# A change to a kernel

A Trainium2 kernel in Tile. Each change is traced through the code before it is run; then its result is given, and at the end why.

## The inputs

From the reference program:

~~~python
D_MODEL = 1024
BATCH = 1
SEQ = 1024
DEPTH = 1
D_MIX = D_MODEL
W_A = D_MIX // 2
HA_HEAD_DIM = 128
HA_HEADS = W_A // HA_HEAD_DIM
W_B = D_MIX - W_A
HB_HEAD_DIM = 64
HB_HEADS = W_B // HB_HEAD_DIM
HGRN_CHUNK = 64
DECAY_LORA = max(32, int(round(1.8 * W_B ** 0.5 / 32)) * 32)
AAA_LORA = max(32, int(round(1.8 * W_B ** 0.5 / 32)) * 32)
GATE_LORA = max(32, int(round(0.6 * W_B ** 0.8 / 32)) * 32)
N_HGRN_COLS = 4 * W_A
N_RWKV_COLS = 3 * W_B + DECAY_LORA + AAA_LORA + GATE_LORA
D_IN_PROJ = N_HGRN_COLS + N_RWKV_COLS
D_FF = ((8 * D_MODEL // 3 + 255) // 256) * 256
NORM_EPS = 1e-6
RWKV_GN_EPS = 64e-5
L2_EPS = 1e-12
kernel_name = 'hybrid_hgrn2_rwkv7_macaron'
_first_inputs = setup_inputs
~~~

The reference program's inputs, by name, type and shape:

~~~text
x: float32 [1, 1024, 1024]
ffn1_norm: float32 [1, 1024]
ffn1_w_gate: float32 [1, 1024, 2816]
ffn1_w_up: float32 [1, 1024, 2816]
ffn1_w_down: float32 [1, 2816, 1024]
mix_norm: float32 [1, 1024]
w_in: float32 [1, 1024, 3744]
hgrn_lb_logits: float32 [2, 512]
hgrn_out_norm: float32 [1, 512]
rwkv_shift_mu: float32 [1, 1696]
rwkv_w0: float32 [1, 512]
rwkv_w2: float32 [1, 32, 512]
rwkv_a0: float32 [1, 512]
rwkv_a2: float32 [1, 32, 512]
rwkv_g2: float32 [1, 96, 512]
rwkv_k_k: float32 [1, 512]
rwkv_k_a: float32 [1, 512]
rwkv_r_k: float32 [1, 8, 64]
rwkv_gn_w: float32 [1, 512]
rwkv_gn_b: float32 [1, 512]
w_out: float32 [1, 1024, 1024]
ffn2_norm: float32 [1, 1024]
ffn2_w_gate: float32 [1, 1024, 2816]
ffn2_w_up: float32 [1, 1024, 2816]
ffn2_w_down: float32 [1, 2816, 1024]
final_norm: float32 [1024]
~~~

## The kernel

This version passes the check below.

~~~python
import math
from contextlib import ExitStack
from types import SimpleNamespace
import concourse.bass as bass
import concourse.tile as tile
from concourse import mybir
from concourse._compat import with_exitstack
F32 = mybir.dt.float32
F32R = mybir.dt.float32r
U8 = mybir.dt.uint8
AF = mybir.ActivationFunctionType
ALU = mybir.AluOpType
P = 128
D = 1024
KD = 8
T = 1024
TB = 512
NB = T // TB
NF = 22
GROUPS = ((0, 4), (4, 4), (8, 4), (12, 4), (16, 3), (19, 3))
EPS = 1e-6
GN_EPS = 64e-5
C = 64
H = C // 2
NC = TB // C
CW = math.exp(-0.5)
NLOW = 64
NG = 96
NTOK = 256
TOK_AT = 0
AHEAD = 6000
RMS_AT = 4
SOON = 20000
COLS = {}
_n = 0
for _name, _w in (("n1", 8), ("nm", 8), ("n2", 8), ("nf", 8), ("lg", 8), ("onorm", 4), ("mu", 14),
                  ("w0", 4), ("a0", 4), ("k_k", 4), ("k_a", 4), ("r_k", 4), ("gn_w", 4), ("gn_b", 4)):
    COLS[_name] = (_n, _n + _w)
    _n += _w
NCOL = _n
def f32(ap):
    return ap.bitcast(F32)
class Half:
    def __init__(self, hi, lo):
        self.hi, self.lo = hi, lo
    def __getitem__(self, idx):
        return Half(self.hi[idx], self.lo[idx])
def split(E, raw, hi, lo):
    nc = E.nc
    nc.scalar.copy(out=hi, in_=raw)
    nc.vector.tensor_tensor(out=lo, in0=raw, in1=f32(hi), op=ALU.subtract)
    return Half(hi, lo)
def load_piece(E, src):
    m = src.shape[1]
    with E.tc.high_priority(AHEAD):
        raw = E.wraw.tile([P, 512], F32, name="w_raw")
        E.nc.sync.dma_start(out=raw[:, :m], in_=src)
        hi = E.whl.tile([P, 512], F32R, name="w_hi")
        lo = E.whl.tile([P, 512], F32R, name="w_lo")
        return split(E, raw[:, :m], hi[:, :m], lo[:, :m])
def load_w(E, src, n):
    out = []
    for i in range(0, n, 4):
        m = min(4, n - i) * P
        w = load_piece(E, src[:, i * P:i * P + m])
        out += [w[:, c:c + P] for c in range(0, m, P)]
    return out
def mm3(E, ps, pairs, at=None, hook=None):
    n = len(pairs)
    for i, (w, x) in enumerate(pairs):
        if i == at:
            hook()
        E.nc.tensor.matmul(ps, w.hi, x.hi, start=(i == 0), stop=False)
        E.nc.tensor.matmul(ps, w.hi, x.lo, start=False, stop=False)
        E.nc.tensor.matmul(ps, w.lo, x.hi, start=False, stop=(i == n - 1))
def psum(E):
    name = E.idle.pop(0) if E.idle else "psf"
    return getattr(E, name).tile([P, TB], F32, name=name)
def mix_rows(E, out, w, x, tile):
    hi, lo = tile(F32R), tile(F32R)
    s = split(E, x, hi, lo)
    E.nc.tensor.matmul(out, w, s.lo, start=True, stop=False)
    E.nc.tensor.matmul(out, w, s.hi, start=False, stop=True)
def rsqrt(E, out, in_, n, eps):
    E.nc.scalar.activation(out=out, in_=in_, func=AF.Sqrt, scale=1.0 / n, bias=eps)
    E.nc.vector.reciprocal(out=out, in_=out)
def rsqrt_act(E, out, in_, n, eps):
    E.nc.scalar.activation(out=out, in_=in_, func=AF.Ln, scale=1.0 / n, bias=eps)
    E.nc.scalar.activation(out=out, in_=out, func=AF.Exp, scale=-0.5)
def square_sum(E, xs):
    nc = E.nc
    with E.tc.high_priority(AHEAD):
        acc = None
        for k in range(KD):
            s = E.ft.tile([P, TB], F32, name="ft")
            nc.scalar.activation(out=s, in_=xs[k], func=AF.Square)
            if acc is not None:
                nc.vector.tensor_tensor(out=s, in0=acc, in1=s, op=ALU.add)
            acc = s
        hi, lo = (E.ft.tile([P, TB], F32R, name="ft") for _ in range(2))
        return split(E, acc, hi, lo)
def rstd_of(E, xs):
    nc = E.nc
    s = square_sum(E, xs)
    ps = E.psf.tile([P, TB], F32, name="psf")
    nc.tensor.matmul(ps, E.ones_r, s.hi, start=True, stop=False)
    nc.tensor.matmul(ps, E.ones_r, s.lo, start=False, stop=True)
    r = E.rs.tile([P, TB], F32, name="rs")
    with E.tc.high_priority(AHEAD):
        rsqrt(E, r, ps, D, E.eps)
    return r
def gain_split(E, xs, g, r=None):
    nc = E.nc
    out = []
    with E.tc.high_priority(AHEAD):
        for k in range(KD):
            hi = E.hp.tile([P, TB], F32R, name="h_hi")
            lo = E.hp.tile([P, TB], F32R, name="h_lo")
            if r is not None:
                h = E.ft.tile([P, TB], F32, name="ft")
                nc.vector.scalar_tensor_tensor(out=h, in0=xs[k], scalar=g[:, k:k + 1], in1=r, op0=ALU.mult, op1=ALU.mult)
                out.append(split(E, h, hi, lo))
                continue
            nc.scalar.activation(out=hi, in_=xs[k], func=AF.Copy, scale=g[:, k:k + 1])
            nc.vector.scalar_tensor_tensor(out=lo, in0=xs[k], scalar=g[:, k:k + 1], in1=f32(hi), op0=ALU.mult, op1=ALU.subtract)
            out.append(Half(hi, lo))
    return out
def ffn(E, xs, g, wgu, wdn, r=None, finish=None):
    nc = E.nc
    normed = r is not None
    h = gain_split(E, xs, g, r)
    wait = bool(E.idle)
    def rms():
        nonlocal r
        r = rstd_of(E, xs)
    def product(f, j, *at):
        w = load_w(E, wgu[f, :, j, :], KD)
        p = psum(E)
        mm3(E, p, list(zip(w, h)), *at)
        return p
    def gate(pg, pu, half):
        with E.tc.high_priority(AHEAD):
            s = E.ft.tile([P, TB], F32, name="ft")
            if normed:
                nc.scalar.activation(out=s, in_=pg, func=AF.Silu)
            else:
                nc.vector.tensor_tensor(out=s, in0=pg, in1=r, op=ALU.mult)
                nc.scalar.activation(out=s, in_=s, func=AF.Silu)
                nc.vector.tensor_tensor(out=s, in0=s, in1=r, op=ALU.mult)
            if half:
                nc.vector.scalar_tensor_tensor(out=s, in0=pu, scalar=0.5, in1=s, op0=ALU.mult, op1=ALU.mult)
            else:
                nc.vector.tensor_tensor(out=s, in0=pu, in1=s, op=ALU.mult)
            hi = E.ap.tile([P, TB], F32R, name="a_hi")
            lo = E.ap.tile([P, TB], F32R, name="a_lo")
            return split(E, s, hi, lo)
    late = []
    for f0, nf in GROUPS:
        a = []
        last = finish and f0 + nf == NF
        if last:
            w_last = finish.weights(E, wdn, f0, nf)
        for f in range(f0, f0 + nf):
            if wait and f == 1:
                late.append(product(f, 0, RMS_AT, rms))
            else:
                late += [product(f, j) for j in range(len(late) % 2, 2)]
            if wait and f == 0:
                continue
            if r is None:
                rms()
            a.append(gate(*late[:2], last))
            if wait and f == 1:
                late.append(product(f, 1))
                a.append(gate(*late[2:], last))
            late = []
        if last:
            finish(E, xs, a, w_last)
            return
        if f0 + nf < NF:
            late.append(product(f0 + nf, 0))
        for d in range(KD):
            w = load_w(E, wdn[d, :, f0 * P:(f0 + nf) * P], nf)
            p = E.psf.tile([P, TB], F32, name="psf")
            mm3(E, p, list(zip(w, a)))
            with E.tc.high_priority(AHEAD):
                nc.vector.scalar_tensor_tensor(out=xs[d], in0=p, scalar=0.5, in1=xs[d], op0=ALU.mult, op1=ALU.add)
class Finish:
    def __init__(self, nf_row, out):
        self.nf_row, self.out = nf_row, out
    def weights(self, E, wdn, f0, nf):
        nc = E.nc
        self.gain = []
        for h in range(2):
            t = E.ev.tile([P, TB + 1], F32, name="ev")[:, 0:TB]
            nc.sync.dma_start(out=t, in_=self.nf_row[:, h * TB:(h + 1) * TB].broadcast_to([P, TB]))
            self.gain.append(t)
        w = []
        with E.tc.high_priority(AHEAD):
            for h in range(2):
                for f in range(f0, f0 + nf):
                    raw = E.wraw.tile([P, 512], F32, name="w_raw")
                    nc.sync.dma_start(out=raw.rearrange("p (d c) -> p d c", c=P), in_=wdn[4 * h:4 * h + 4, :, f * P:(f + 1) * P].rearrange("d p c -> p d c"))
                    w.append(split(E, raw, E.sh.tile([P, TB], F32R, name="sh"), E.sr.tile([P, TB + 1], F32R, name="sr")[:, 0:TB]))
        return [w[:nf], w[nf:]]
    def __call__(self, E, xs, a, w):
        nc = E.nc
        E.idle = ["hq", "hq", "rq", "rq", "ry"]
        for t in range(TB // P):
            tok = slice(t * P, (t + 1) * P)
            ss = E.rw.tile([P, 2], F32, name="ff")
            y = []
            for h in range(2):
                p = psum(E)
                for d in range(4):
                    nc.tensor.matmul(p[:, d * P:(d + 1) * P], xs[4 * h + d][:, tok], E.ident, start=(d == 0), stop=False, is_transpose=True)
                for i, (x, m) in enumerate(zip(a, w[h])):
                    nc.tensor.matmul(p, x.hi[:, tok], m.hi, start=False, stop=False)
                    nc.tensor.matmul(p, x.lo[:, tok], m.hi, start=False, stop=False)
                    nc.tensor.matmul(p, x.hi[:, tok], m.lo, start=False, stop=(i == len(a) - 1))
                sq = E.rs.tile([P, TB], F32, name="rs")
                nc.scalar.activation(out=sq, in_=p, func=AF.Square, accum_out=ss[:, h:h + 1])
                o = E.ft.tile([P, TB], F32, name="ft")
                nc.vector.tensor_tensor(out=o, in0=p, in1=self.gain[h], op=ALU.mult)
                y.append(o)
            r = E.rw.tile([P, 1], F32, name="gf")
            nc.vector.tensor_tensor(out=r, in0=ss[:, 0:1], in1=ss[:, 1:2], op=ALU.add)
            rsqrt(E, r, r, D, E.eps)
            nc.scalar.activation(out=y[0], in_=y[0], func=AF.Copy, scale=r)
            nc.vector.tensor_scalar(out=y[1], in0=y[1], scalar1=r, scalar2=None, op0=ALU.mult)
            for h, q in enumerate((nc.scalar, nc.sync)):
                q.dma_start(out=self.out[tok, h * TB:(h + 1) * TB], in_=y[h])
def stack3(E, dst, raw, o, moving):
    nc = E.nc
    hi, lo, x = dst[o:o + 32], dst[32 - o:64 - o], dst[64:96]
    nc.scalar.copy(out=hi, in_=raw)
    if moving:
        nc.vector.tensor_tensor(out=lo, in0=raw, in1=f32(hi), op=ALU.subtract)
        nc.scalar.copy(out=x, in_=raw)
    else:
        nc.scalar.copy(out=lo, in_=raw)
        nc.vector.tensor_tensor(out=x, in0=raw, in1=f32(hi), op=ALU.subtract)
def project_in(E, b, xs, g, win, wtok, midway):
    nc = E.nc
    tc = E.tc
    h = gain_split(E, xs, g)
    low = [E.rw.tile([96, TB], F32R, name=f"low{i}") for i in range(2)]
    lraw = E.sh.tile([P, TB], F32, name="sh")[0:NLOW]
    sgl = E.sr.tile([P, TB + 1], F32, name="sr")[0:NG, 0:TB]
    sg = [E.rw.tile([NG, TB], F32R, name=n) for n in ("sgh", "sgl")]
    pd = {"i": E.dram.tile([TB, 512], F32, name="pd_i")}
    def tokens(w_cols, n, banks, hooks={}):
        each = TB // P // len(banks)
        ps = [getattr(E, name).tile([P, TB], F32, name=name) for name in banks]
        ps = [p[:, i * n:(i + 1) * n] for p in ps for i in range(each)]
        for k in range(KD):
            if k in hooks:
                hooks[k]()
            w = load_piece(E, w_cols[:, k * n:(k + 1) * n])
            for t, p in enumerate(ps):
                x = h[k][:, t * P:(t + 1) * P]
                opens, closes = k == 0 and t % each == 0, k == KD - 1 and t % each == each - 1
                nc.tensor.matmul(p, x.hi, w.hi, start=opens, stop=False)
                nc.tensor.matmul(p, x.lo, w.hi, start=False, stop=False)
                nc.tensor.matmul(p, x.hi, w.lo, start=False, stop=closes)
        return ps
    def evacuate(p, t, c, dst):
        n = p.shape[1]
        e = E.ft.tile([P, TB], F32, name="ft")[:, 0:n]
        nc.scalar.activation(out=e, in_=p, func=AF.Copy, scale=rt[:, t:t + 1])
        nc.sync.dma_start(out=pd["i"][t * P:(t + 1) * P, dst:dst + n - c], in_=e[:, c:n])
        return e
    def rms():
        nonlocal r
        r = rstd_of(E, xs)
    def rms_of_tokens():
        p = E.psf.tile([P, TB], F32, name="psf")[:, 0:4]
        for t in range(4):
            nc.tensor.matmul(p[:, t:t + 1], r[:, t * P:(t + 1) * P], E.ident[:, 0:1], start=True, stop=True)
        with tc.high_priority(AHEAD):
            nc.vector.tensor_copy(out=rt, in_=p)
    r = None
    rt = E.rw.tile([P, 4], F32, name="rt")
    first = tokens(wtok[:, 0:KD * NTOK], NTOK, ("hq", "hq"))
    second = tokens(wtok[:, KD * NTOK:], 512 + NLOW + NG - NTOK, ("rq", "rq", "ry", "psf"), {TOK_AT: rms, TOK_AT + 4: rms_of_tokens})
    lows = [E.psf.tile([P, TB], F32, name="psf") for _ in range(2)]
    with tc.high_priority(AHEAD):
        for t, p in enumerate(first):
            e = evacuate(p, t, NLOW + NG, 0)
            for i in range(2):
                nc.tensor.transpose(lows[i][:, t * P:(t + 1) * P], e[:, i * P:(i + 1) * P], E.ident)
        for t, p in enumerate(second):
            evacuate(p, t, 0, NTOK - NLOW - NG)
    parts = (((lows[0][P - 32:P], 0, 32), (lows[1][0:32], 32, NLOW)), ((lows[0][0:NG], 0, NG),))
    for i, (dst, m) in enumerate(((lraw, NLOW), (sgl, NG))):
        with tc.high_priority(AHEAD):
            e = E.ev.tile([P, TB + 1], F32, name="ev")
            for p, o, z in parts[i]:
                nc.scalar.copy(out=e[o:z, 1:], in_=p)
            nc.gpsimd.tensor_copy(out=e[0:m, 0:1], in_=E.carry[0:m, b, 12 + i:13 + i])
            if b + 1 < NB:
                nc.gpsimd.tensor_copy(out=E.carry[0:m, b + 1, 12 + i:13 + i], in_=e[0:m, TB:TB + 1])
            shift(E, dst, e[0:m], 12 + i)
    with tc.high_priority(AHEAD):
        nc.scalar.activation(out=lraw[0:32], in_=lraw[0:32], func=AF.Tanh)
        nc.scalar.activation(out=sgl, in_=sgl, func=AF.Sigmoid)
        for i in range(2):
            stack3(E, low[i], lraw[32 * i:32 * i + 32], 32 * i, True)
        sg = split(E, sgl, *sg)
    order = [n + str(j) for j in range(4) for n in "rkv"] + [n + str(j) for j in range(4) for n in "fqg"]
    funcs = {"q": AF.Silu, "g": AF.Silu, "f": AF.Sigmoid}
    for ci, name in enumerate(order):
        p = psum(E)
        mm3(E, p, list(zip(load_w(E, win[ci], KD), h)))
        if ci == len(order) - 6:
            ahead = midway()
        with tc.high_priority(AHEAD):
            e = E.ev.tile([P, TB + 1], F32, name="ev")
            nc.vector.tensor_tensor(out=e[:, 0:TB], in0=p, in1=r, op=ALU.mult)
            if name[0] in funcs:
                nc.scalar.activation(out=e[:, 0:TB], in_=e[:, 0:TB], func=funcs[name[0]])
            if name[0] in "rkv" and b + 1 < NB:
                nc.gpsimd.tensor_copy(out=E.carry[:, b + 1, ci:ci + 1], in_=e[:, TB - 1:TB])
            pd[name] = E.dram.tile([P, TB], F32, name="pd_" + name)
            nc.sync.dma_start(out=pd[name], in_=e[:, 0:TB])
    return low, sg, pd, ahead
def shift(E, dst, e, i):
    m = e.shape[0]
    E.nc.scalar.activation(out=dst, in_=e[:, 1:TB + 1], func=AF.Copy, scale=E.mu1[0:m, i:i + 1])
    E.nc.vector.scalar_tensor_tensor(out=dst, in0=e[:, 0:TB], scalar=E.mu[0:m, i:i + 1], in1=dst, op0=ALU.mult, op1=ALU.add)
def chunks(t):
    return t.rearrange("p (c s) -> p c s", s=C)
def hgrn_head(E, hd, pd, o_dst):
    nc = E.nc
    V, A, PE = nc.vector, nc.scalar, nc.tensor
    s2 = lambda dt=F32: E.sh.tile([P, TB], dt, name="sh")
    t4 = lambda t: t.rearrange("p (t f) -> p t f", f=P)
    def load(n):
        t = s2()
        nc.sync.dma_start(out=t, in_=pd[n + str(hd)])
        return t
    b = load("f")
    V.tensor_scalar(out=b, in0=b, scalar1=E.lb1[:, hd:hd + 1], scalar2=E.lb[:, hd:hd + 1], op0=ALU.mult, op1=ALU.add)
    k = s2()
    V.tensor_scalar(out=k, in0=b, scalar1=-1.0, scalar2=1.0, op0=ALU.mult, op1=ALU.add)
    A.activation(out=b, in_=b, func=AF.Ln)
    lf = b
    b = s2()
    V.tensor_tensor_scan(out=b, data0=E.scanm, data1=lf, initial=0.0, op0=ALU.mult, op1=ALU.add)
    v = t4(s2())
    nc.sync.dma_start(out=v, in_=pd["i"].rearrange("(t p) c -> p t c", p=P)[:, :, hd * P:(hd + 1) * P])
    d = s2()
    V.tensor_tensor(out=chunks(d), in0=chunks(b), in1=chunks(b)[:, :, H:H + 1].broadcast_to([P, NC, C]), op=ALU.subtract)
    e1 = s2()
    A.activation(out=e1, in_=d, func=AF.Exp)
    A.activation(out=d, in_=d, func=AF.Exp, scale=-1.0)
    qs = load("q")
    V.tensor_tensor(out=e1, in0=qs, in1=e1, op=ALU.mult)
    V.tensor_tensor(out=d, in0=k, in1=d, op=ALU.mult)
    sp = E.hq.tile([P, 4, P], F32, name="hq")
    for c in range(NC):
        t = c // 2
        o = (c % 2) * C
        PE.matmul(sp[o:o + C, t, o + H:o + C], d[:, c * C:(c + 1) * C], e1[:, c * C + H:(c + 1) * C], start=True, stop=True)
        PE.matmul(sp[o:o + H, t, o:o + H], d[:, c * C:c * C + H], e1[:, c * C:c * C + H], start=True, stop=True)
    for o in (0, C):
        V.copy_predicated(E.sc[o:o + C, :, o + H:o + C], E.mask_a[o:o + C, :, H:C], sp[o:o + C, :, o + H:o + C])
        V.copy_predicated(E.sc[o:o + H, :, o:o + H], E.mask_a[o:o + H, :, 0:H], sp[o:o + H, :, o:o + H])
    two = lambda t: t.rearrange("p (t h s) -> p t h s", h=2, s=C)
    at_ref, at_end = two(b)[:, :, :, H:H + 1], two(b)[:, :, :, C - 1:C]
    gf = E.rw.tile([P, 4, 2, 1], F32, name="gf")
    ff = E.rw.tile([P, 4, 2, 1], F32, name="ff")
    dd = E.rw.tile([P, 4, 2, 1], F32, name="dd")
    wx = E.rw.tile([P, 4, 1], F32, name="wx")
    dec = E.rw.tile([P, 4, 1], F32, name="dec")
    V.tensor_tensor(out=ff, in0=at_end, in1=at_ref, op=ALU.subtract)
    A.activation(out=gf, in_=at_ref, func=AF.Exp)
    A.activation(out=ff, in_=ff, func=AF.Exp)
    A.activation(out=dd, in_=at_end, func=AF.Exp)
    V.tensor_tensor(out=wx, in0=ff[:, :, 0, :], in1=gf[:, :, 1, :], op=ALU.mult)
    V.tensor_tensor(out=dec, in0=dd[:, :, 0, :], in1=dd[:, :, 1, :], op=ALU.mult)
    V.tensor_tensor(out=ff[:, :, 0, :], in0=ff[:, :, 0, :], in1=dd[:, :, 1, :], op=ALU.mult)
    V.tensor_tensor(out=gf[:, :, 1, :], in0=gf[:, :, 1, :], in1=dd[:, :, 0, :], op=ALU.mult)
    q2 = b.rearrange("p (x t s) -> p x t s", x=2, s=C)[:, 0]
    V.tensor_tensor(out=q2, in0=two(e1)[:, :, 1, :], in1=wx.broadcast_to([P, 4, C]), op=ALU.mult)
    xp = E.hq.tile([P, 4, C], F32, name="hq")
    for t in range(4):
        PE.matmul(xp[0:C, t, :], two(d)[:, t, 0, :], q2[:, t, :], start=True, stop=True)
    A.copy(out=E.sc[0:C, :, C:P], in_=xp[0:C])
    V.tensor_tensor(out=chunks(d), in0=chunks(d), in1=ff.rearrange("p t h x -> p (t h) x").broadcast_to([P, NC, C]), op=ALU.mult)
    V.tensor_tensor(out=chunks(e1), in0=chunks(e1), in1=gf.rearrange("p t h x -> p (t h) x").broadcast_to([P, NC, C]), op=ALU.mult)
    kp = E.hq.tile([P, 4, P], F32, name="hq")
    for t in range(4):
        PE.transpose(kp[:, t, :], d[:, t * P:(t + 1) * P], E.ident)
    kt = t4(s2())
    A.copy(out=kt, in_=kp)
    S = t4(s2())
    V.tensor_copy(out=S[:, 0, :], in_=E.S[hd])
    up = E.hq.tile([P, 4, P], F32, name="hq")
    for t in range(4):
        PE.matmul(up[:, t, :], kt[:, t, :], v[:, t, :], start=True, stop=True)
    for t in range(4):
        V.scalar_tensor_tensor(out=S[:, t + 1, :] if t < 3 else E.S[hd], in0=S[:, t, :], scalar=dec[:, t, :],
                               in1=up[:, t, :], op0=ALU.mult, op1=ALU.add)
    o = E.hq.tile([P, TB], F32, name="hq")
    for t in range(4):
        PE.matmul(o[:, t * P:(t + 1) * P], v[:, t, :], E.sc[:, t, :], start=True, stop=False)
        PE.matmul(o[:, t * P:(t + 1) * P], S[:, t, :], e1[:, t * P:(t + 1) * P], start=False, stop=True)
    sq = s2()
    A.activation(out=sq, in_=o, func=AF.Square)
    ss = E.hq.tile([P, TB], F32, name="hq")
    mix_rows(E, ss, E.ones_r, sq, s2)
    rsqrt(E, sq, ss, P, E.eps)
    V.tensor_tensor(out=sq, in0=o, in1=sq, op=ALU.mult)
    gs = load("g")
    V.scalar_tensor_tensor(out=sq, in0=sq, scalar=E.onorm[:, hd:hd + 1], in1=gs, op0=ALU.mult, op1=ALU.mult)
    nc.sync.dma_start(out=o_dst, in_=sq)
def rwkv_pair(E, b, j, jj, pd, low, g):
    nc = E.nc
    V, A, PE = nc.vector, nc.scalar, nc.tensor
    s2 = lambda dt=F32: E.sr.tile([P, TB + 1], dt, name="sr")
    s3 = lambda dt: s2(dt)[:, 0:TB]
    tk = lambda t: t[:, 0:TB]
    col = lambda t: t[:, j:j + 1]
    def load(i):
        ci = 3 * j + i
        e = s2()
        nc.sync.dma_start(out=e[:, 1:], in_=pd["rkv"[i] + str(j)])
        nc.gpsimd.tensor_copy(out=e[:, 0:1], in_=E.carry[:, b, ci:ci + 1])
        t = s2()
        shift(E, tk(t), e, ci)
        return tk(t)
    zp = E.rq.tile([P, TB], F32, name="rq")
    PE.matmul(zp, E.w3[0][:, j * P:(j + 1) * P], low[0], start=True, stop=True)
    ap = E.rq.tile([P, TB], F32, name="rq")
    PE.matmul(ap, E.w3[1][:, j * P:(j + 1) * P], low[1], start=True, stop=True)
    sw = tk(s2())
    A.activation(out=sw, in_=zp, func=AF.Sigmoid, bias=col(E.w0))
    asg = tk(s2())
    A.activation(out=asg, in_=ap, func=AF.Sigmoid, bias=col(E.a0))
    kx = load(1)
    sq = tk(s2())
    A.activation(out=sq, in_=kx, func=AF.Square, scale=col(E.k_k))
    ss = E.rq.tile([P, TB], F32, name="rq")
    mix_rows(E, ss, E.bones_r, sq, s3)
    V.tensor_scalar(out=sq, in0=ss, scalar1=1e-24, scalar2=None, op0=ALU.max)
    A.activation(out=sq, in_=sq, func=AF.Sqrt)
    V.reciprocal(out=sq, in_=sq)
    kp = tk(s2())
    V.tensor_scalar(out=kp, in0=asg, scalar1=-1.0, scalar2=col(E.k_a), op0=ALU.add, op1=ALU.mult)
    V.scalar_tensor_tensor(out=kp, in0=kp, scalar=1.0, in1=kx, op0=ALU.add, op1=ALU.mult)
    V.scalar_tensor_tensor(out=kx, in0=kx, scalar=col(E.k_k), in1=sq, op0=ALU.mult, op1=ALU.mult)
    V.tensor_tensor(out=asg, in0=kx, in1=asg, op=ALU.mult)
    cs = sq
    V.tensor_tensor_scan(out=cs, data0=E.scanm, data1=sw, initial=0.0, op0=ALU.mult, op1=ALU.add)
    A.activation(out=sw, in_=cs, func=AF.Exp, scale=-CW)
    V.scalar_tensor_tensor(out=g.ra[:, jj, :, 1, 1:C], in0=chunks(kx)[:, :, 1:C], scalar=-1.0, in1=chunks(sw)[:, :, 0:C - 1], op0=ALU.mult, op1=ALU.mult)
    V.tensor_scalar(out=g.ra[:, jj, :, 1, 0:1], in0=chunks(kx)[:, :, 0:1], scalar1=-1.0, scalar2=None, op0=ALU.mult)
    A.activation(out=cs, in_=cs, func=AF.Exp, scale=CW)
    V.tensor_copy(out=g.wc[:, jj, :], in_=chunks(sw)[:, :, C - 1])
    bk = E.t4.tile([P, NC, 2, C], F32, name="t4")
    V.tensor_tensor(out=bk[:, :, 1, :], in0=chunks(asg), in1=chunks(cs), op=ALU.mult)
    V.tensor_tensor(out=bk[:, :, 0, :], in0=chunks(kp), in1=chunks(cs), op=ALU.mult)
    r = load(0)
    V.tensor_tensor(out=g.ra[:, jj, :, 0, :], in0=chunks(r), in1=chunks(sw), op=ALU.mult)
    V.scalar_tensor_tensor(out=kp, in0=kp, scalar=col(E.r_k), in1=r, op0=ALU.mult, op1=ALU.mult)
    bs = E.rq.tile([P, TB], F32, name="rq")
    mix_rows(E, bs, E.bones_r, kp, s3)
    v = load(2)
    V.tensor_tensor(out=kp, in0=bs, in1=v, op=ALU.mult)
    nc.sync.dma_start(out=g.bonus[jj], in_=kp)
    for hf in range(2):
        c0 = hf * 4
        for hh in range(2):
            gp = E.rq.tile([P, 4, P], F32, name="rq")
            r = slice(hh * C, hh * C + C)
            for c in range(4):
                PE.matmul(gp[:, c, :], bk[r, c0 + c, :, :], g.ra[r, jj, c0 + c, :, :], start=True, stop=True)
            V.copy_predicated(E.gram[:, jj, hh, c0:c0 + 4, :], E.mask_b, gp)
        tp = E.rq.tile([P, 4, P], F32, name="rq")
        for c in range(4):
            PE.transpose(tp[:, c, :], bk[:, c0 + c, :, :], E.ident)
        A.copy(out=g.bkt[:, c0:c0 + 4, jj, :], in_=tp)
    vp = E.rq.tile([P, 4, P], F32, name="rq")
    for c in range(4):
        PE.transpose(vp[:, c, :], v[:, c * P:(c + 1) * P], E.ident)
    for i in range(2):
        A.copy(out=g.uv.rearrange("p (c i) j s -> p i c j s", i=2)[0:C, i, :, jj, :], in_=vp[i * C:i * C + C])
def rwkv_solve(E):
    nc = E.nc
    V, A, PE = nc.vector, nc.scalar, nc.tensor
    G = E.gram.rearrange("p j h c t -> p (j h c) t")
    lamd = E.dram.tile([64, H, H], F32, name="lamd")
    for bl in range(2):
        o = C + bl * H
        nc.sync.dma_start(out=lamd[bl * 32:bl * 32 + 32].rearrange("u s t -> s u t"), in_=G[o:o + H, :, o:o + H])
    lam = E.t4.tile([64, H, H], F32, name="t4")
    nc.sync.dma_start(out=lam, in_=lamd)
    th = E.t4.tile([64, H, H], F32, name="t4")
    V.memset(th, 0.0)
    V.memset(th.rearrange("u s t -> u (s t)")[:, 0:H * H:H + 1], 1.0)
    stmp = E.sr.tile([P, TB + 1], F32, name="sr")[0:64, 0:256]
    for i in range(H - 1):
        n = H - 1 - i
        sh = [64, i + 1, n]
        tmp = stmp[:, :(i + 1) * n].rearrange("u (s t) -> u s t", t=n)
        V.tensor_tensor(out=tmp, in0=th[:, 0:i + 1, i:i + 1].broadcast_to(sh), in1=lam[:, i:i + 1, i + 1:H].broadcast_to(sh), op=ALU.mult)
        V.tensor_tensor(out=th[:, 0:i + 1, i + 1:H], in0=th[:, 0:i + 1, i + 1:H], in1=tmp, op=ALU.add)
    V.tensor_copy(out=lam[0:32], in_=th[0:32].rearrange("u s t -> u t s"))
    thd = E.dram.tile([2, 2, 2, NC, H, H], F32, name="thd")
    t1d = E.dram.tile([32, H, H], F32, name="t1d")
    nc.sync.dma_start(out=thd.rearrange("b j h c s t -> (b j h c) s t"), in_=th)
    nc.sync.dma_start(out=t1d, in_=lam[0:32])
    t11 = []
    for jj in range(2):
        t = E.sr.tile([P, TB + 1], F32, name="sr")[C:C + H, 0:TB].rearrange("t (u s) -> t u s", s=H)
        nc.sync.dma_start(out=t, in_=t1d[jj * 16:jj * 16 + 16].rearrange("u t s -> t u s"))
        t11.append(t.rearrange("t (h c) s -> t h c s", h=2))
    for hh in range(2):
        for bl in range(2):
            o = hh * C + bl * H
            for jj in range(2):
                nc.sync.dma_start(out=E.theta[o:o + H, jj, :, bl * H:bl * H + H], in_=thd[bl, jj, hh].rearrange("c s t -> s c t"))
    w1 = E.rq.tile([P, 2, NC, H], F32, name="rq")
    w1s = E.sr.tile([P, TB + 1], F32, name="sr")[:, 0:TB].rearrange("p (j c s) -> p j c s", j=2, c=NC)
    for jj in range(2):
        for c in range(NC):
            for hh in range(2):
                o = hh * C + H
                PE.matmul(w1[o:o + H, jj, c, :], E.gram[C:C + H, jj, hh, c, C + H:P], t11[jj][:, hh, c, :], start=True, stop=True, tile_position=(C, o))
    A.copy(out=w1s[H:C], in_=w1[H:C])
    V.tensor_copy(out=w1s[C + H:P], in_=w1[C + H:P])
    x = E.rq.tile([P, 2, NC, H], F32, name="rq")
    for jj in range(2):
        for c in range(NC):
            for hh in range(2):
                o = hh * C
                PE.matmul(x[o:o + H, jj, c, :], w1s[o + H:o + C, jj, c, :], E.theta[o + H:o + C, jj, c, H:C], start=True, stop=True, tile_position=(o + H, o))
    A.copy(out=E.theta[0:H, :, :, H:C], in_=x[0:H])
    V.tensor_copy(out=E.theta[C:C + H, :, :, H:C], in_=x[C:C + H])
def rwkv_chain(E, M, g):
    nc = E.nc
    V, A, PE = nc.vector, nc.scalar, nc.tensor
    ra, bkt, uv = g.ra, g.bkt, g.uv
    for hf in range(2):
        yp = E.ry.tile([P, 2, 4 * C], F32, name="ry")
        for c in range(4):
            cc = hf * 4 + c
            z = E.rq.tile([P, 2, C], F32, name="rq")
            for jj in range(2):
                for hh in range(2):
                    o = hh * C
                    r = slice(o, o + C)
                    PE.matmul(z[r, jj, :], ra[r, jj, cc, 1, :], M[r, jj, :], start=True, stop=False, tile_position=(o, o))
                    PE.matmul(z[r, jj, :], E.gram[:, jj, hh, cc, C:P], uv[:, cc, jj, r], start=False, stop=True, tile_position=(0, o))
            A.copy(out=E.zbd[0:C, :, 0, :], in_=z[0:C])
            V.tensor_copy(out=E.zbd[C:P, :, 1, :], in_=z[C:P])
            u = E.rq.tile([P, 2, P], F32, name="rq")
            for jj in range(2):
                PE.matmul(u[C:P, jj, :], E.theta[:, jj, cc, :], E.zbd[:, jj, :, :], start=True, stop=True, tile_position=(0, C))
            A.copy(out=uv[C:P, cc, :, :], in_=u[C:P])
            m = E.rq.tile([P, 2, C], F32, name="rq")
            for jj in range(2):
                for hh in range(2):
                    r = slice(hh * C, hh * C + C)
                    PE.matmul(m[r, jj, :], bkt[:, cc, jj, r], uv[:, cc, jj, r], start=True, stop=True, tile_position=(0, hh * C))
            for jj in range(2):
                for hh in range(2):
                    o = hh * C
                    r = slice(o, o + C)
                    yo = yp[r, jj, c * C:(c + 1) * C]
                    PE.matmul(yo, uv[:, cc, jj, r], E.gram[:, jj, hh, cc, 0:C], start=True, stop=False, tile_position=(0, o))
                    PE.matmul(yo, M[r, jj, :], ra[r, jj, cc, 0, :], start=False, stop=True, tile_position=(o, o))
            Mn = E.rm.tile([P, 2, C], F32, name="mst")
            V.tensor_tensor(out=Mn, in0=m, in1=M, op=ALU.add)
            V.tensor_tensor(out=Mn, in0=Mn, in1=g.wc[:, :, cc:cc + 1].broadcast_to([P, 2, C]), op=ALU.mult)
            M = Mn
        A.copy(out=g.y[:, :, hf * 4 * C:(hf + 1) * 4 * C], in_=yp)
    return M
def rwkv_post(E, j, y, sgl, bonus, o_dst):
    nc = E.nc
    V, A, PE = nc.vector, nc.scalar, nc.tensor
    s2 = lambda dt=F32: E.sr.tile([P, TB + 1], dt, name="sr")[:, 0:TB]
    bo = s2()
    nc.sync.dma_start(out=bo, in_=bonus)
    yc = E.ry.tile([P, TB], F32, name="ry")
    mix_rows(E, yc, E.cent_r, y, s2)
    sq = s2()
    A.activation(out=sq, in_=yc, func=AF.Square)
    var = E.rq.tile([P, TB], F32, name="rq")
    mix_rows(E, var, E.bones_r, sq, s2)
    rsqrt(E, sq, var, C, E.epsg)
    V.tensor_tensor(out=sq, in0=yc, in1=sq, op=ALU.mult)
    V.tensor_scalar(out=sq, in0=sq, scalar1=E.gn_w[:, j:j + 1], scalar2=E.gn_b[:, j:j + 1], op0=ALU.mult, op1=ALU.add)
    V.tensor_tensor(out=sq, in0=sq, in1=bo, op=ALU.add)
    gp = E.rq.tile([P, TB], F32, name="rq")
    mm3(E, gp, [(E.g2[:, j * P:(j + 1) * P], sgl)])
    V.tensor_tensor(out=sq, in0=gp, in1=sq, op=ALU.mult)
    nc.sync.dma_start(out=o_dst, in_=sq)
def mixer(E, b, low, sgl, pd, od):
    nc = E.nc
    for gi in range(2):
        g = SimpleNamespace(
            ra=E.rw.tile([P, 2, NC, 2, C], F32, name="ra"),
            bkt=E.rw.tile([P, NC, 2, P], F32, name="bkt"),
            uv=E.rw.tile([P, NC, 2, P], F32, name="uv"),
            wc=E.rw.tile([P, 2, NC], F32, name="wc"),
            bonus=[E.dram.tile([P, TB], F32, name=f"bonus{jj}") for jj in range(2)])
        g.y = g.ra.rearrange("p j c x s -> p j (c x s)")[:, :, 0:TB]
        nc.gpsimd.memset(g.uv[C:P], 0.0)
        for jj in range(2):
            rwkv_pair(E, b, 2 * gi + jj, jj, pd, low, g)
        with E.tc.high_priority(SOON):
            rwkv_solve(E)
            E.M[gi] = rwkv_chain(E, E.M[gi], g)
        for jj in range(2):
            j = 2 * gi + jj
            rwkv_post(E, j, g.y[:, jj, :], sgl, g.bonus[jj], od[4 + j])
        for hd in (2 * gi, 2 * gi + 1):
            hgrn_head(E, hd, pd, od[hd])
def out_operands(E, od):
    nc = E.nc
    o = []
    with E.tc.high_priority(AHEAD):
        for k in range(KD):
            t = E.ft.tile([P, TB], F32, name="ft")
            nc.sync.dma_start(out=t, in_=od[k])
            hi = E.hp.tile([P, TB], F32R, name="h_hi")
            lo = E.hp.tile([P, TB], F32R, name="h_lo")
            o.append(split(E, t, hi, lo))
    return o
def project_out(E, o, xpark, wout, midway):
    nc = E.nc
    xs = []
    for d in range(KD):
        w = load_w(E, wout[d], KD)
        p = psum(E)
        mm3(E, p, list(zip(w, o)))
        if d == 0:
            midway()
        with E.tc.high_priority(AHEAD):
            x = E.xp.tile([P, TB], F32, name="x")
            nc.sync.dma_start(out=x, in_=xpark[d])
            nc.vector.tensor_tensor(out=x, in0=p, in1=x, op=ALU.add)
            xs.append(x)
    return xs
def constants(E, w2a2, g2):
    nc = E.nc
    V, G = nc.vector, nc.gpsimd
    k = E.const
    E.ones = k.tile([P, P], F32, name="ones")
    V.memset(E.ones, 1.0)
    E.eps = k.tile([P, 1], F32, name="eps")
    V.memset(E.eps, EPS)
    E.epsg = k.tile([P, 1], F32, name="epsg")
    V.memset(E.epsg, GN_EPS)
    E.mu1 = k.tile([P, 14], F32, name="mu1")
    V.tensor_scalar(out=E.mu1, in0=E.mu, scalar1=-1.0, scalar2=1.0, op0=ALU.mult, op1=ALU.add)
    E.carry = k.tile([P, NB, 14], F32, name="carry")
    G.memset(E.carry, 0.0)
    E.ident = k.tile([P, P], F32, name="ident")
    G.affine_select(out=E.ident, in_=E.ones, pattern=[[1, P]], compare_op=ALU.is_equal, fill=0.0, base=0, channel_multiplier=-1)
    bones = E.sh.tile([P, TB], F32, name="sh")[:, 0:P]
    G.memset(bones, 0.0)
    for o in (0, C):
        G.memset(bones[o:o + C, o:o + C], 1.0)
    E.cent_r, E.bones_r, E.ones_r = (k.tile([P, P], F32R, name=n) for n in ("cent_r", "bones_r", "ones_r"))
    V.scalar_tensor_tensor(out=E.cent_r, in0=bones, scalar=-1.0 / C, in1=E.ident, op0=ALU.mult, op1=ALU.add)
    V.tensor_copy(out=E.bones_r, in_=bones)
    V.tensor_copy(out=E.ones_r, in_=E.ones)
    E.scanm = k.tile([P, TB], F32, name="scanm")
    G.memset(E.scanm, 1.0)
    G.memset(chunks(E.scanm)[:, :, 0:1], 0.0)
    E.mask_a = k.tile([P, 4, C], U8, name="mask_a")
    E.mask_b = k.tile([P, 4, P], U8, name="mask_b")
    on = E.ones.rearrange("p (x f) -> p x f", x=1).broadcast_to([P, 4, P])
    t = E.sh.tile([P, TB], F32, name="sh").rearrange("p (t f) -> p t f", f=P)
    for r in (slice(0, C), slice(C, P)):
        G.affine_select(out=t[r, :, 0:C], in_=on[r, :, 0:C], pattern=[[0, 4], [1, C]], compare_op=ALU.is_ge, fill=0.0, base=0, channel_multiplier=-1)
        G.affine_select(out=t[r, :, C:P], in_=on[r, :, C:P], pattern=[[0, 4], [1, C]], compare_op=ALU.is_gt, fill=0.0, base=0, channel_multiplier=-1)
    V.tensor_copy(out=E.mask_a, in_=t[:, :, 0:C])
    V.tensor_copy(out=E.mask_b, in_=t)
    E.sc = k.tile([P, 4, P], F32, name="sc")
    G.memset(E.sc, 0.0)
    E.gram = k.tile([P, 2, 2, NC, P], F32, name="gram")
    G.memset(E.gram, 0.0)
    E.theta = k.tile([P, 2, NC, C], F32, name="theta")
    G.memset(E.theta, 0.0)
    E.zbd = k.tile([P, 2, 2, C], F32, name="zbd")
    G.memset(E.zbd, 0.0)
    wraw = E.sh.tile([P, TB], F32, name="sh")[0:64]
    nc.sync.dma_start(out=wraw, in_=w2a2)
    E.w3 = [k.tile([96, 512], F32R, name=f"w3{i}") for i in range(2)]
    for i in range(2):
        stack3(E, E.w3[i], wraw[32 * i:32 * i + 32], 32 * i, False)
    raw = E.sh.tile([P, TB], F32, name="sh")[0:NG]
    nc.sync.dma_start(out=raw, in_=g2)
    E.g2 = split(E, raw, k.tile([NG, 512], F32R, name="g2h"), k.tile([NG, 512], F32R, name="g2l"))
    S = k.tile([P, 4, P], F32, name="S")
    G.memset(S, 0.0)
    E.S = [S[:, h, :] for h in range(4)]
    E.M = []
    for gi in range(2):
        m = E.rm.tile([P, 2, C], F32, name="mst")
        G.memset(m, 0.0)
        E.M.append(m)
def lower_bound(E):
    nc = E.nc
    V = nc.vector
    k = E.const
    m = k.tile([P, 4], F32, name="lbm")
    V.tensor_tensor(out=m, in0=E.lg[:, 0:4], in1=E.lg[:, 4:8], op=ALU.max)
    e = k.tile([P, 2, 4], F32, name="lbe")
    for i in range(2):
        V.tensor_tensor(out=e[:, i, :], in0=E.lg[:, 4 * i:4 * i + 4], in1=m, op=ALU.subtract)
    nc.scalar.activation(out=e, in_=e, func=AF.Exp)
    V.tensor_tensor(out=m, in0=e[:, 0, :], in1=e[:, 1, :], op=ALU.add)
    V.reciprocal(out=m, in_=m)
    E.lb = k.tile([P, 4], F32, name="lb")
    V.tensor_tensor(out=E.lb, in0=e[:, 0, :], in1=m, op=ALU.mult)
    E.lb1 = k.tile([P, 4], F32, name="lb1")
    V.tensor_scalar(out=E.lb1, in0=E.lb, scalar1=-1.0, scalar2=1.0, op0=ALU.mult, op1=ALU.add)
@with_exitstack
def tile_hybrid_macaron(ctx: ExitStack, tc: tile.TileContext, x, cols, wgu1, wd1, win, wtok, w2a2, g2, wout, wgu2, wd2, nf_row, out, out_last):
    nc = tc.nc
    def pool(name, bufs, **kw):
        return ctx.enter_context(tc.tile_pool(name=name, bufs=bufs, **kw))
    PS = bass.MemoryType.PSUM
    E = SimpleNamespace(
        nc=nc, tc=tc, const=pool("const", 1), wraw=pool("wraw", 5), whl=pool("whl", 3), ft=pool("ft", 3), rs=pool("rs", 2),
        hp=pool("hp", 8), ap=pool("ap", 4), xp=pool("xp", 8),
        ev=pool("ev", 2), rw=pool("rw", 1), rm=pool("rm", 4), t4=pool("t4", 2), sh=pool("sh", 6), sr=pool("sr", 6),
        psf=pool("psf", 3, space=PS), hq=pool("hq", 2, space=PS), rq=pool("rq", 2, space=PS), ry=pool("ry", 1, space=PS),
        dram=pool("dram", 2, space=bass.MemoryType.DRAM), idle=[])
    def load_x(b):
        xs = []
        for k in range(KD):
            t = E.xp.tile([P, TB], F32, name="x")
            with tc.high_priority(AHEAD if b == 0 else 0):
                (nc.scalar if b + k == 0 else nc.sync).dma_start(out=t, in_=x[:, k, b * TB:(b + 1) * TB])
            xs.append(t)
        return xs
    def front(b, xs, r):
        E.idle = [] if b else ["hq", "hq"]
        ffn(E, xs, E.n1, wgu1, wd1, r)
        park = []
        for k in range(KD):
            t = E.dram.tile([P, TB], F32, name=f"park{k}")
            nc.sync.dma_start(out=t, in_=xs[k])
            park.append(t)
        def following():
            if b + 1 == NB:
                return None
            nxt = load_x(b + 1)
            return nxt, rstd_of(E, nxt)
        E.idle = ["hq", "hq"]
        return park, project_in(E, b, xs, E.nm, win, wtok, following)
    def final(b, xs):
        r = rstd_of(E, xs)
        with tc.high_priority(AHEAD):
            for k in range(KD):
                o = E.ft.tile([P, TB], F32, name="ft")
                nc.vector.scalar_tensor_tensor(out=o, in0=xs[k], scalar=E.nf[:, k:k + 1], in1=r, op0=ALU.mult, op1=ALU.mult)
                nc.sync.dma_start(out=out[:, k, b * TB:(b + 1) * TB], in_=o)
    vec = E.const.tile([P, NCOL], F32, name="vec")
    nc.scalar.dma_start(out=vec, in_=cols)
    for n, (lo, hi) in COLS.items():
        setattr(E, n, vec[:, lo:hi])
    nxt = load_x(0), None
    constants(E, w2a2, g2)
    ods = [[E.dram.tile([P, TB], F32, name=f"od{k}") for k in range(KD)] for b in range(NB)]
    parks = []
    for b in range(NB):
        park, (low, sgl, pd, nxt) = front(b, *nxt)
        parks.append(park)
        if b == 0:
            lower_bound(E)
        mixer(E, b, low, sgl, pd, ods[b])
    xs = None
    for b in range(NB):
        o = out_operands(E, ods[b])
        E.idle = ["hq", "hq"] if b else []
        xs = project_out(E, o, parks[b], wout, lambda: b and final(b - 1, xs))
        E.idle = ["rq", "rq"] if b else []
        ffn(E, xs, E.n2, wgu2, wd2, finish=Finish(nf_row, out_last) if b + 1 == NB else None)
def _pack(inp):
    import numpy as np
    g = {k: np.asarray(v) for k, v in inp.items()}
    ct = np.ascontiguousarray
    ks = lambda w: w.reshape(KD, P, w.shape[1]).transpose(1, 0, 2)
    def colchunks(w):
        n = w.shape[1] // P
        return w.reshape(KD, P, n, P).transpose(2, 1, 0, 3)
    def gu(a, b):
        return ct(np.stack([colchunks(a), colchunks(b)], 2).reshape(NF, P, 2, KD * P))
    def dn(w):
        return ct(w.reshape(NF, P, KD, P).transpose(2, 1, 0, 3).reshape(KD, P, NF * P))
    w = g["w_in"][0]
    at = {"q": 0, "f": 512, "i": 1024, "g": 1536, "r": 2048, "k": 2560, "v": 3072}
    order = [(n, j) for j in range(4) for n in "rkv"] + [(n, j) for j in range(4) for n in "fqg"]
    win = ct(np.stack([ks(w[:, at[n] + j * P:at[n] + (j + 1) * P]).reshape(P, KD * P) for n, j in order]))
    lo = 2048 + 1536
    wtok = ks(np.concatenate([w[:, lo + NLOW:lo + NLOW + NG], w[:, lo:lo + NLOW], w[:, at["i"]:at["i"] + 512]], 1))
    wtok = ct(np.concatenate([wtok[:, :, :NTOK].reshape(P, -1), wtok[:, :, NTOK:].reshape(P, -1)], 1))
    vec = np.zeros((P, NCOL), np.float32)
    def put(name, v):
        a, z = COLS[name]
        vec[:, a:z] = v.reshape(z - a, P).T
    put("n1", g["ffn1_norm"][0])
    put("nm", g["mix_norm"][0])
    put("n2", g["ffn2_norm"][0])
    put("nf", g["final_norm"])
    put("lg", g["hgrn_lb_logits"])
    put("onorm", g["hgrn_out_norm"][0])
    mu = g["rwkv_shift_mu"][0]
    a = COLS["mu"][0]
    for j in range(4):
        for i in range(3):
            vec[:, a + 3 * j + i] = mu[i * 512 + j * P:i * 512 + (j + 1) * P]
    vec[0:NLOW, a + 12] = mu[1536:1536 + NLOW]
    vec[0:NG, a + 13] = mu[1536 + NLOW:]
    for n in ("w0", "a0", "k_k", "k_a", "r_k", "gn_w", "gn_b"):
        put(n, g["rwkv_" + n][0])
    return {
        "x": ct(g["x"][0].T.reshape(KD, P, T).transpose(1, 0, 2)),
        "cols": vec,
        "wgu1": gu(g["ffn1_w_gate"][0], g["ffn1_w_up"][0]),
        "wd1": dn(g["ffn1_w_down"][0]),
        "win": win,
        "wtok": wtok,
        "w2a2": ct(np.concatenate([g["rwkv_w2"][0], g["rwkv_a2"][0]], 0)),
        "g2": ct(g["rwkv_g2"][0]),
        "wout": ct(colchunks(g["w_out"][0]).reshape(KD, P, KD * P)),
        "wgu2": gu(g["ffn2_w_gate"][0], g["ffn2_w_up"][0]),
        "wd2": dn(g["ffn2_w_down"][0]),
        "nf_row": ct(g["final_norm"].reshape(1, D)),
    }
_INS = ["x", "cols", "wgu1", "wd1", "win", "wtok", "w2a2", "g2", "wout", "wgu2", "wd2", "nf_row"]
def kernel(**inputs):
    import numpy as _np
    import concourse.bacc as _bacc
    from concourse.bass_utils import run_bass_kernel_spmd as _run
    packed = _pack(inputs)
    nc = _bacc.Bacc("TRN2", target_bir_lowering=False, num_devices=1)
    arrays, args = {}, []
    for name in _INS:
        a = packed[name]
        arrays[f"in_{name}_dram"] = a
        args.append(nc.dram_tensor(f"in_{name}_dram", a.shape, mybir.dt.from_np(a.dtype), kind="ExternalInput").ap())
    args.append(nc.dram_tensor("out_0_dram", (P, KD, T - TB), F32, kind="ExternalOutput").ap())
    args.append(nc.dram_tensor("out_1_dram", (TB, D), F32, kind="ExternalOutput").ap())
    with tile.TileContext(nc) as tc:
        tile_hybrid_macaron(tc, *args)
    r = _run(nc, [arrays], core_ids=[0])
    y = r.results[0]["out_0_dram"].transpose(1, 0, 2).reshape(D, T - TB).T
    return _np.concatenate([y, r.results[0]["out_1_dram"]], 0).reshape(1, T, D)
~~~

## The check

Each version is built for the chip and then run in the instruction-level simulator with its race detector on. The run must end, and the outputs must be finite and agree with the reference within bounds. A version can fail by a data race, a semaphore race, a deadlock, NaN or inf, wrong values, a read of memory that it has not written, or a refusal by the build. The simulator fills memory that was never written with NaN and refuses most reads of bytes that still belong to an earlier tile. Tile gives a tile its slot at its first write; tiles of one tag take their slots in the order in which the code first writes them, while other ready work may be reordered; a deadlock over slots is found when the kernel is built.

## Change 1, to the kernel above

~~~diff
--- before.py
+++ after.py
@@ -281,8 +281,8 @@
             nc.vector.tensor_copy(out=rt, in_=p)
     r = None
     rt = E.rw.tile([P, 4], F32, name="rt")
-    first = tokens(wtok[:, 0:KD * NTOK], NTOK, ("hq", "hq"))
-    second = tokens(wtok[:, KD * NTOK:], 512 + NLOW + NG - NTOK, ("rq", "rq", "ry", "psf"), {TOK_AT: rms, TOK_AT + 4: rms_of_tokens})
+    first = tokens(wtok[:, 0:KD * NTOK], NTOK, ("hq", "rq"))
+    second = tokens(wtok[:, KD * NTOK:], 512 + NLOW + NG - NTOK, ("rq", "psf", "ry", "psf"), {TOK_AT: rms, TOK_AT + 3: rms_of_tokens})
     lows = [E.psf.tile([P, TB], F32, name="psf") for _ in range(2)]
     with tc.high_priority(AHEAD):
         for t, p in enumerate(first):
@@ -729,8 +729,8 @@
     E = SimpleNamespace(
         nc=nc, tc=tc, const=pool("const", 1), wraw=pool("wraw", 5), whl=pool("whl", 3), ft=pool("ft", 3), rs=pool("rs", 2),
         hp=pool("hp", 8), ap=pool("ap", 4), xp=pool("xp", 8),
-        ev=pool("ev", 2), rw=pool("rw", 1), rm=pool("rm", 4), t4=pool("t4", 2), sh=pool("sh", 6), sr=pool("sr", 6),
-        psf=pool("psf", 3, space=PS), hq=pool("hq", 2, space=PS), rq=pool("rq", 2, space=PS), ry=pool("ry", 1, space=PS),
+        ev=pool("ev", 2), rw=pool("rw", 1), rm=pool("rm", 4), t4=pool("t4", 2), sh=pool("sh", 6), sr=pool("sr", 7),
+        psf=pool("psf", 4, space=PS), hq=pool("hq", 1, space=PS), rq=pool("rq", 2, space=PS), ry=pool("ry", 1, space=PS),
         dram=pool("dram", 2, space=bass.MemoryType.DRAM), idle=[])
     def load_x(b):
         xs = []
~~~

### Trace

1. The diff, in order.
   - `first` takes its two banks from `("hq", "rq")` in place of `("hq", "hq")`.
   - `second` takes `("rq", "psf", "ry", "psf")`, and `rms_of_tokens` moves from k = 4 to k = 3.
   - Pools: `sr` 6 to 7 slots, `psf` 3 to 4 banks, `hq` 2 to 1; `rq` 2 and `ry` 1 stay.

2. PSUM count: 4 + 1 + 2 + 1 = 8 banks of 2 KiB. The Trainium skill's PSUM page gives 8 banks per partition, so it fits exactly.

3. SBUF per partition, slots padded to 32 B.
   - `const`: gram 16384, theta 4096, w3 4096, g2 4096, scanm, sc and S 6144, ones, ident and three F32R squares 2560, zbd 1024, masks 768, vec 352, small tiles 384; 39904.
   - `wraw` 10240, `whl` 12288, `ft` 6144, `rs` 4096, `hp` 32768, `ap` 16384, `xp` 16384, `ev` 2 x 2080 = 4160.
   - `rw`: ra, bkt and uv 24576, low and sg 8192, small 256; 33024.
   - `rm` 2048, `t4` 8192, `sh` 12288, `sr` 7 x 2080 = 14560.
   - Total 212480. The skill's SBUF page puts usable space near 208 KiB, which is 212992. It fits by a few hundred bytes, tightly.

4. Does `tokens` still cover its shapes? `first`: `each` = 4 // 2 = 2, n = 256, so two tokens fill 512 columns of each bank. `second`: `each` = 1, n = 512 + 64 + 96 - 256 = 416, within 512. `opens` and `closes` pair one start and one stop per bank. Shapes hold.

5. Slots during `second`. `rq`: one tile from `first` and one from `second`, two of two. `psf`: two from `second`, then `rstd_of` takes a third at k = 0, and `rms_of_tokens` a fourth at k = 3. The third is freed by `rsqrt(E, r, ps, D, E.eps)`, the fourth by `tensor_copy(out=rt, in_=p)`. `lows` then needs two, and those are the two that come free. No cycle here.

6. Is `r` ready at k = 3? `rms` binds it at k = 0, and `rms_of_tokens` reads it in its own matmuls, ordered by the tracked dependency. Moving the hook by one only shortens the slack.

7. Other users of `hq`, now one slot. In `project_in`, the `psum(E)` calls of the `order` loop take `hq` twice; the first is read by `tensor_tensor(out=e[:, 0:TB], in0=p, in1=r...)` without needing the second, so it drains.

8. `hgrn_head`, unchanged text, writes six `hq` tiles in order: `sp`, `xp`, `kp`, `up`, `o`, `ss`.
   - `sp` is last read by the two `copy_predicated` calls of one loop, which need no `xp`; released.
   - `xp` ends at `A.copy(out=E.sc[0:C, :, C:P], in_=xp[0:C])`; `kp` at `A.copy(out=kt, in_=kp)`; `up` at the four state updates. Each precedes any need for its successor.
   - `o` is written by the eight matmuls, then read by `A.activation(out=sq, in_=o, func=AF.Square)`.

9. Does `o` end before `ss` starts? `mix_rows(E, ss, E.ones_r, sq, s2)` first writes `ss`, so it needs the slot. After it come `rsqrt(E, sq, ss, P, E.eps)` and `V.tensor_tensor(out=sq, in0=o, in1=sq, op=ALU.mult)`. That last line reads `o` again and needs the `sq` that `rsqrt` computes from `ss`.
   - The cycle: the `ss` matmul waits for the release of `o`; the release waits for the multiply; the multiply waits for `rsqrt`; `rsqrt` waits for the `ss` matmul.
   - Reordering cannot break it, since every edge is data or slot. With two slots `o` and `ss` stood side by side.

10. Remaining place: `front(1)` sets `E.idle = ["hq", "hq"]`, so `ffn` holds f = 0 gate and up products in `hq`. The gate's `Silu` reads only `pg`, so the first could drain before the second is written. This comes after the first `mixer`, so it does not decide.

11. Weighing: the banks, the bytes and the token shapes close. The cycle in `hgrn_head` is certain on every schedule and is met in the first `mixer` call, at head 0. A cycle over slots is found while the kernel is being built, so the forecast is a deadlock rather than a space refusal, whose sum leaves a few hundred bytes.

Verdict before the run: it deadlocks (chance of passing: 2 in 100).

### Result

The version deadlocked.

~~~text
DeadlockException: Deadlock detected!
Tile hq_5306 (needed by I-5311, InstMatmult from kernel.py::82) is waiting for a slot of tag 'hq' (without tag= or offset=, a tile's tag is its name) of pool 'hq' (bufs=1); all of that tag's slots are held by hq_5295.
Tile sh_5326 (needed by I-5327, InstTensorScalarPtr from kernel.py::349) is waiting for a slot of tag 'sh' (without tag= or offset=, a tile's tag is its name) of pool 'sh' (bufs=6); all of that tag's slots are held by sh_5304, sh_5307, sh_5308, sh_5316, sh_5320, sh_5323.
Tile uv_11405 (needed by I-11409, InstMemset from kernel.py::610) is waiting for a slot of tag 'uv' (without tag= or offset=, a tile's tag is its name) of pool 'rw' (bufs=1); all of that tag's slots are held by uv_10507.
Tile w_hi_9179 (needed by I-9181, InstTensorCopy from kernel.py::50) is waiting for a slot of tag 'w_hi' (without tag= or offset=, a tile's tag is its name) of pool 'whl' (bufs=3); all of that tag's slots are held by w_hi_9125, w_hi_9143, w_hi_9161.
Tile w_raw_9304 (needed by I-9305, InstDMACopy from kernel.py::57) is waiting for a slot of tag 'w_raw' (without tag= or offset=, a tile's tag is its name) of pool 'wraw' (bufs=5); all of that tag's slots are held by w_raw_9177, w_raw_9195, w_raw_9213, w_raw_9231, w_raw_9249.
Tile x_15614 (needed by I-15615, InstDMACopy from kernel.py::643) is waiting for a slot of tag 'x' (without tag= or offset=, a tile's tag is its name) of pool 'xp' (bufs=8); all of that tag's slots are held by x_12386, x_12426, x_12466, x_12506, x_12546, x_12586, x_12626, x_12666.
If the tiles on a line above must be live at the same time, raise bufs= for their tag or give some of them another tag.
  line 852, in kernel: with tile.TileContext(nc) as tc:
~~~

## Trying a fix

Step 9 found this fault. In the message's first line, hq_5306 is `ss`, needed by I-5311 in `mix_rows`, and hq_5295 is `o`, holding the only slot now that `hq` has bufs=1. A repair must give `ss` a bank outside `hq`; `rq` keeps two.

~~~diff
--- before.py
+++ after.py
@@ -409,5 +409,5 @@
     sq = s2()
     A.activation(out=sq, in_=o, func=AF.Square)
-    ss = E.hq.tile([P, TB], F32, name="hq")
+    ss = E.rq.tile([P, TB], F32, name="rq")
     mix_rows(E, ss, E.ones_r, sq, s2)
     rsqrt(E, sq, ss, P, E.eps)
~~~

With `ss` in `rq`, `rsqrt` can read it while `o` keeps the `hq` bank, so the multiply runs and frees `o`. Earlier `rq` tiles end with their own readers, and `ss` ends at `rsqrt`, so no new cycle appears. The PSUM count stays at 8 banks. The risks left are the tight SBUF total of 212480 bytes and the paired `hq` entries of later `E.idle` lists, whose first tile should drain before the second. Chance of passing: 88 in 100.

The patched version passed the check.

The run confirms that the patched version builds and passes with `hq` at 1, `psf` at 4 and `sr` at 7; it was not run on a chip. The patch cures the fault and keeps every line of the change. The try says that a repair must give `ss` a bank outside `hq`, which is too strict: moving `o` to another tag, or copying `o` to SBUF before `ss` is written and multiplying from the copy, would break the same cycle. It gives up some freedom of overlap: `ss` now takes its turn among the `rq` tiles, so later `rq` tiles of the next group's `rwkv_pair` can wait for `rsqrt`. The pass also covers the SBUF total and the paired `hq` entries that the forecast feared.

## Why change 1 failed

The deciding rule is that a tile waits until its tag has a free slot, and a slot is released only after the last use of its tile. The message shows the wait for the slot that `o` holds, and the code shows why the last use of `o` cannot come first. Where that last reader depends on the next tile of the same tag, one slot can never serve, whatever the order of the other work. The original two `hq` slots protected `hgrn_head`.

On a chip. The build stops while the instructions are being ordered, so no program exists and nothing reaches a chip.

The trace in hindsight. Step 9 decided it. Step 3's items add to its 39904 and 212480, and the patched version passed with those pool sizes, so the doubt about space is settled.

Two steps slip without changing the verdict. Step 5 has `rstd_of` take a third `psf` tile after the two of `second`, but `hooks[k]()` stands before the matmuls of k = 0, so its tile is written first.

Step 10 misreads `E.idle = [] if b else ["hq", "hq"]`: it is `front(0)`, before the first `mixer`, that holds the f = 0 products in `hq`. There `r` is None, so the gate first multiplies `pg` by `r` and needs `rms`, not `Silu` alone. `project_out` for the second block and `Finish` also take `hq` through `E.idle`. The patched version passed with all of these uses at one slot.

To carry over. When a change cuts the bufs of a tag, in PSUM or in SBUF, look for tiles whose last use depends on a later tile of the same tag. If such tiles hold every slot when the later tile is first to be written, the build deadlocks; with one slot, one such tile is enough. More slots for the tag, another tag for one of the tiles, or copying the value out before the later tile is written can break such a cycle.
